# A change to a kernel

A Trainium2 kernel in Tile. Each change is traced through the code before it is run; then its result is given, and at the end why.

## The inputs

From the reference program:

~~~python
D_MODEL = 1024
BATCH = 1
SEQ = 256
DEPTH = 2
DEC_BATCH = 1
DEC_SEQ = 1024
PAST_LEN = 256
GRID_W = 64
EPS = 1e-6
H_A = 8
Q_LORA = 256
KV_LORA = 128
NOPE = 64
ROPE = 32
V_A = 64
D_A = H_A * V_A
ROPE_FREQ = ROPE // 4
ROPE_THETA = 10000.0
Q_BLOCK = 128
H_B = 4
DK_B = 128
DV_B = 128
D_B = H_B * DV_B
CONV_K = 3
CHUNK = 64
D_MIX = D_A + D_B
IN_SIZES = (Q_LORA, KV_LORA, ROPE, D_A, H_B * DK_B, H_B * DK_B, H_B * DV_B, D_B, 2 * H_B, 2 * H_B)
IN_DIM = Q_LORA + KV_LORA + ROPE + D_A + 2 * H_B * DK_B + H_B * DV_B + D_B + 4 * H_B
kernel_name = "hybrid_mla_gdn_diffusion_step"
F32 = jnp.float32
_drawn_inputs = setup_inputs
def setup_inputs(seed: int = 0) -> dict:
    key = jax.random.key(seed)
    ks = jax.random.split(key, 24)
    nrm = lambda k, shape, s: jax.random.normal(k, shape, F32) * s
    dt = jnp.exp(jax.random.uniform(ks[20], (DEPTH, 2, H_B), F32, np.log(1e-3), np.log(1e-1)))
    return {
        "x_prompt": nrm(ks[0], (BATCH, SEQ, D_MODEL), 1.0),
        "x_sample": nrm(ks[1], (DEC_BATCH, DEC_SEQ, D_MODEL), 1.0),
        "cache_ckv": nrm(ks[2], (DEC_BATCH, DEPTH, PAST_LEN, KV_LORA), 1.0),
        "cache_kpe": nrm(ks[3], (DEC_BATCH, DEPTH, PAST_LEN, ROPE), 1.0),
        "state_gdn": nrm(ks[4], (DEC_BATCH, DEPTH, 2, H_B, DK_B, DV_B), 0.1),
        "c": nrm(ks[5], (DEC_BATCH, D_MODEL), 1.0),
        "c_ctx": nrm(ks[6], (D_MODEL,), 1.0),
        "norm_w": 1.0 + nrm(ks[7], (DEPTH, D_MODEL), 0.02),
        "w_ada": nrm(ks[8], (DEPTH, D_MODEL, 3 * D_MODEL), D_MODEL ** -0.5),
        "b_ada": nrm(ks[9], (DEPTH, 3 * D_MODEL), 0.02),
        "w_in": nrm(ks[10], (DEPTH, D_MODEL, IN_DIM), D_MODEL ** -0.5),
        "q_a_norm": 1.0 + nrm(ks[11], (DEPTH, Q_LORA), 0.02),
        "w_qb": nrm(ks[12], (DEPTH, Q_LORA, H_A * (NOPE + ROPE)), Q_LORA ** -0.5),
        "kv_a_norm": 1.0 + nrm(ks[13], (DEPTH, KV_LORA), 0.02),
        "w_kvb": nrm(ks[14], (DEPTH, KV_LORA, H_A * (NOPE + V_A)), KV_LORA ** -0.5),
        "conv_w": nrm(ks[15], (DEPTH, CONV_K, 3 * H_B * DK_B), CONV_K ** -0.5),
        "a_log": jnp.log(jax.random.uniform(ks[16], (DEPTH, 2, H_B), F32, 1.0, 16.0)),
        "dt_bias": dt + jnp.log(-jnp.expm1(-dt)),
        "o_norm": 1.0 + nrm(ks[17], (DEPTH, DV_B), 0.02),
        "w_out": nrm(ks[18], (DEPTH, D_MIX, D_MODEL), D_MIX ** -0.5),
        "final_norm": 1.0 + nrm(ks[19], (D_MODEL,), 0.02),
    }
def setup_inputs(seed=0):
    import zlib
    import numpy as np
    out = dict(_drawn_inputs(seed))
    spreads = {}
    factors = {'cache_ckv': 4.987,
     'cache_kpe': 8.0,
     'q_a_norm': 8.0,
     'o_norm': 6.249,
     'final_norm': 2.829}
    for name, (base, spread) in spreads.items():
        noise = np.random.default_rng([zlib.crc32(name.encode()), seed]).standard_normal(out[name].shape)
        drawn = base * np.exp(spread * noise) if base else spread * noise
        out[name] = __import__('jax').numpy.asarray(drawn.astype(out[name].dtype))
    for name, factor in factors.items():
        out[name] = (out[name] * factor).astype(out[name].dtype)
    return out
~~~

## The kernel

This version passes the check below. Parts that the changes do not touch are left out, as marked.

~~~python
from collections import deque
from contextlib import ExitStack, contextmanager
import numpy as np
import concourse.bass as bass
from concourse import mybir
F32 = mybir.dt.float32
F32R = mybir.dt.float32r
AF = mybir.ActivationFunctionType
ALU = mybir.AluOpType
AX = mybir.AxisListType
PSUM = bass.MemoryType.PSUM
DRAM = bass.MemoryType.DRAM
P = 128
DM = 1024
KD = DM // P
SEQ = 256
NS = 1024
T = SEQ + NS
NT = T // P
PAST = 256
NK = T + PAST
DEPTH = 2
HA = 8
HB = 4
GW = 64
EPS = 1e-6
SCALE = 96.0 ** -0.5
BLK = ((0, 256), (256, 512), (768, 512))
TP = T + 2
NEG = -1e30
XB = 6
WB = 8
TAIL = 6
ORDER = 'misc k0 q0 v0 l0 l1 gb0 lk ga0 k1 q1 v1 k2 q2 v2 k3 q3 v3 gb1 gb2 gb3 ga1 ga2 ga3'
PR = dict(ada=2.2, w=2.5, e=2.4, load=2.3, s=1, g=2, p=2.1, kp=2.2, q2=2.2, lat=1, oa=2.45, rope=2.44, prep0=3, prep=3, vv=3, main=4, fin=2, ex=4, red=3, red0=3, prec=5, ldc=4.5, mm=5, fc=1)
VADD = (3, 7, 11)
VLAST = 1
VWO = 0
PMB = 2
PACE = (0, 0, 0, 1, 2, 3, 4, 4, 5, 6, 7)
def coff(c):
    return c * P + (2 if c >= 2 else 0)
class Thread:
    def __init__(self, prio, gen, t):
        self.prio, self.gen, self.t = prio, gen, t
        self.q, self.wait = deque(), None
class Sched:
    CODE = {"PE": 0, "S": 1, "V": 2, "G": 3, "D": 4}
    LAT = (
# ... lines 50 to 55 left out
    WINDOW, IDLE = 3413, 1000
    clk, wr, rd, pred, hist, pending = {}, {}, {}, {}, {}, {}
    banks = []
    active = None
    bw = 0.0
    spin = None
    busy = deque()
    seq = 0
    half = False
    psum = set()
    def __init__(self):
        self.th = []
        self.flags = set()
        self.t = 0.0
    def add(self, prio, gen):
        Sched.push(lambda: self.th.append(Thread(prio, gen, self.t)))
    def flag(self, name):
        Sched.push(lambda: self.flags.add(name))
    @staticmethod
    def push(f):
        if Sched.active is None:
            f()
        else:
            Sched.active.q.append(f)
    def run(self):
        while self.th:
            best = None
            for t in self.th:
                if t.q:
                    op = t.q[0]
                    if not isinstance(op, Op):
                        r = 0.0
                    elif op.blocker():
                        continue
                    else:
                        r = op.start()
                elif t.wait is None or t.wait in self.flags:
                    r = t.t
                elif t.wait == "bank" and Sched.banks:
                    r = max(t.t, min(Sched.banks))
                else:
                    continue
                if best is None or (r, t.prio) < best[:2]:
                    best = (r, t.prio, t)
            assert best, [(t.gen, t.wait) for t in self.th]
            r, _, t = best
            if t.q:
                if isinstance(t.q[0], Op):
                    self.t = t.t = max(t.t, r)
                Sched.step(t)
                while t.q and isinstance(t.q[0], Op) and t.q[0].half and not t.q[0].blocker():
                    Sched.step(t)
                continue
# ... lines 109 to 116 left out
            self.th = [x for x in self.th if x.q or x.wait != "end"]
            if t.wait == "end" and t.q:
                t.gen, t.wait = iter(()), None
    @contextmanager
    def side(self, prio):
        th, old = Thread(prio, iter(()), self.t), Sched.active
        self.th.append(th)
        Sched.active = th
        yield
        Sched.active = old
    @staticmethod
    def force(op):
        while op in op.thread.q:
            b = op.thread.q[0]
            b = b.blocker() if isinstance(b, Op) else None
            if b:
                Sched.force(b)
            else:
                Sched.step(op.thread)
    @staticmethod
    def step(t):
        op = t.q.popleft()
        if isinstance(op, Op):
            op.emit()
        else:
            op()
    @staticmethod
    def keep_warm(s):
        c = Sched.clk.get("PE", 0.0)
        while Sched.busy and Sched.busy[0][1] < s - Sched.WINDOW:
            Sched.busy.popleft()
        gap = s - c
        idle = max(0, c - max(s - Sched.WINDOW, 0)) - sum(b - max(a, s - Sched.WINDOW) for a, b in Sched.busy)
        n = int((gap - max(150, Sched.IDLE - idle)) / 214)
        for _ in range(n):
            Sched.spin()
        if n > 0:
            Sched.busy.append((c, c + 214 * n))
    @staticmethod
    def after(x, eng):
        return (x >> 3) + Sched.LAT[x & 7][eng] if x else 0
    @staticmethod
    def span(x):
        sh = [int(q) for q in x.tensor.shape]
        n = int(np.prod(sh))
        dram = x.space == DRAM
        row = n if dram else n // sh[0]
        g = 1 if x.space == PSUM else min(max(row // 64, 1), 64)
        if x.space == PSUM:
            Sched.psum.add(x.name)
        if x.name not in Sched.wr:
            Sched.wr[x.name], Sched.rd[x.name] = [0] * (4 * g + 1), [0] * (4 * g + 1)
        ap = [(int(a), int(b)) for a, b in x.ap]
        lo = int(x.offset) % row
        hi = min(lo + sum(a * (b - 1) for a, b in (ap if dram else ap[1:])), row - 1)
        if x.space == PSUM:
            lo, hi = 0, row - 1
        p0 = 0 if dram else int(x.start_partition())
        q0, q1 = (0, 0) if dram else (p0 // 32, (p0 + int(x.shape[0]) - 1) // 32)
        return x.name, [(q * g + lo * g // row, q * g + hi * g // row + 1) for q in range(q0, q1 + 1)]
class Op:
    def __init__(self, call, eng, ns, outs, ins):
        self.call, self.eng, self.ns = call, eng, ns
        self.outs, self.ins = [Sched.span(x) for x in outs], [Sched.span(x) for x in ins]
        self.thread = Sched.active
        self.half = outs[0].start_partition() if eng == "PE" and int(outs[0].shape[0]) <= 64 else None
        self.names = {n for n, _ in self.outs}
        Sched.seq += 1
        self.seq = Sched.seq
        for n, _ in self.outs + self.ins:
            Sched.pending.setdefault(n, []).append(self)
    def blocker(self):
        for n, _ in self.outs:
            for y in Sched.pending[n]:
                if y.seq < self.seq and y.thread is not self.thread:
                    return y
        for n, _ in self.ins:
            for y in Sched.pending[n]:
                if y.seq < self.seq and y.thread is not self.thread and n in y.names:
                    return y
    def start(self):
        s, g = Sched.clk.get(self.eng, 0.0), self.eng
        for n, sp in self.ins:
            for a, b in sp:
                s = max(s, Sched.after(max(Sched.wr[n][a:b]), g))
            if n in Sched.psum:
                x = max(Sched.rd[n])
                if x & 7 != Sched.CODE[g]:
                    s = max(s, Sched.after(x, g))
        for n, sp in self.outs:
            for a, b in sp:
                for x in (Sched.rd, Sched.wr) if g not in ("PE", "D") else (Sched.rd,):
                    x = max(x[n][a:b])
                    if x & 7 != Sched.CODE[g]:
                        s = max(s, Sched.after(x, g))
            p = Sched.pred.get(n)
            if isinstance(p, str):
                s = max(s, Sched.after(max(Sched.wr[p]), g), Sched.after(max(Sched.rd[p]), g))
            elif p is not None:
                s = max(s, p)
        return s
    def emit(self):
        s = self.start()
        if self.eng == "PE":
            if self.half:
                self.ns = 20
            elif Sched.half and self.half is None:
                s += 85
            Sched.half = self.half is not None
        e = s + self.ns
        if self.eng == "PE":
            Sched.keep_warm(s)
            Sched.busy.append((s, e))
        if self.eng == "D":
            e = Sched.bw = max(s + 1100, Sched.bw) + self.ns
        Sched.clk[self.eng] = s + 450 if self.eng == "D" else e
        e = int(e) * 8 + Sched.CODE[self.eng]
        for n, sp in self.ins:
            r = Sched.rd[n]
            for a, b in sp:
                r[a:b] = [max(q, e) for q in r[a:b]]
        for n, sp in self.outs:
            w = Sched.wr[n]
            for a, b in sp:
                w[a:b] = [max(q, e) for q in w[a:b]]
            Sched.pred.pop(n, None)
        for n, _ in self.outs + self.ins:
            Sched.pending[n].remove(self)
        self.call()
class Eng:
    def __init__(self, eng, key):
        self.eng, self.key = eng, key
    def __getattr__(self, name):
        f = getattr(self.eng, name)
        def g(*a, **k):
            aps = [x for x in list(a[1:]) + list(k.values()) if hasattr(x, "start_partition")]
            acc = k.get("accum_out")
            outs = [a[0]] if acc is None else [a[0], acc]
            op = Op(lambda: f(*a, **k), self.key, self.ns(name, a, k, aps), outs, [x for x in aps if x is not acc])
            if Sched.active is None:
                op.emit()
            else:
                Sched.active.q.append(op)
        return g
    def ns(self, name, a, k, aps):
        size = lambda t: int(np.prod(t.shape[1:]))
        n = size(a[0])
        if self.key == "D":
            return int(np.prod(a[0].shape)) * 4 / 360
        if self.key == "PE":
            if name == "transpose":
                return 109
            if n == 1:
                return 214
            f = 0.4219 * (1 if a[2].dtype == F32R else 4)
            return f * max(n, min(int(a[1].shape[1]), 128))
        if name == "tensor_reduce":
            n = size(a[1])
        ptr = sum(size(x) == 1 for x in aps)
        if self.key == "S":
            return 51 + 0.8333 * n + 93 * ptr + 42 * (aps[0].space != PSUM)
        if self.key == "G":
            if k.get("op") == ALU.pow:
                return 300 + 165 * n
            if name == "memset":
                return 40 + 0.86 * n
            return 300 + 3 * n if name == "tensor_scalar" else 150 + 2.105 * n
        fast = name in ("tensor_copy", "tensor_scalar", "memset") and all(x.space != PSUM for x in aps)
        return 67 + n * (0.53 if fast else 6.3 if name == "reciprocal" else 1.045) + 61 * ptr
class Pool:
    def __init__(self, pool, bufs):
        self.pool, self.bufs, self.t0 = pool, bufs, Sched.clk.get("PE", 0.0)
    def tile(self, shape, dtype, tag=None, name=None, bufs=None):
        k = dict(name=name)
        p = self.t0
        if tag is not None:
            k["tag"] = tag
            h = Sched.hist.setdefault((id(self), tag), [])
            b = bufs or self.bufs
            if len(h) >= b:
                p = h[-b]
                while Sched.pending.get(p):
                    Sched.force(Sched.pending[p][0])
        if bufs is not None:
            k["bufs"] = bufs
        t = self.pool.tile(shape, dtype, **k)
        Sched.span(t)
        Sched.pred[t.name] = p
        if tag is not None:
            h.append(t.name)
        return t
def body(tc, I, O):
    nc = tc.nc
    ctx = ExitStack()
    ctx.enter_context(tc.manual_schedule())
    for d in (Sched.clk, Sched.wr, Sched.rd, Sched.pred, Sched.hist, Sched.pending):
        d.clear()
    Sched.banks, Sched.active, Sched.bw = [0.0] * 7, None, 0.0
    Sched.busy.clear()
    def open_pool(stack, name, bufs=1, **k):
        return Pool(stack.enter_context(tc.tile_pool(name=name, bufs=bufs, **k)), bufs)
    PE, V, S, G, SY = Eng(nc.tensor, "PE"), Eng(nc.vector, "V"), Eng(nc.scalar, "S"), Eng(nc.gpsimd, "G"), Eng(nc.sync, "D")
    GD = Eng(nc.gpsimd, "D")
    cp = open_pool(ctx, "cp")
    dp = open_pool(ctx, "dp", space=DRAM)
    pp = open_pool(ctx, "pp", bufs=7, space=PSUM)
    sp = open_pool(ctx, "sp", space=PSUM)
    def bank(name):
        yield "bank"
        Sched.banks.remove(min(Sched.banks))
        t = pp.pool.tile([P, 512], F32, tag="mm", name=name)
        Sched.span(t)
        return t
    def free(t):
        Sched.push(lambda: Sched.banks.append(Sched.after(max(Sched.wr[t.name] + Sched.rd[t.name]), "PE")))
    def const(name, shape):
        t = cp.tile(shape, F32, name=name)
        SY.dma_start(t, I[name])
        return t
    cvec = const("cvec", [P, 2, KD])
    ident = const("ident", [P, P])
    vecs = const("vecs", [P, DEPTH, 12])
    spare = sp.pool.tile([P, P], F32, name="spare")
    Sched.spin = lambda: nc.tensor.matmul(spare, ident, ident, start=True, stop=True)
    twos = cp.tile([P, 64], F32, name="twos")
    V.memset(twos, 2.0)
    pw = cp.tile([P, 2], F32, name="pw")
    V.memset(pw[:, 0:1], -0.5)
    V.memset(pw[:, 1:2], 0.5)
    epsb = cp.tile([P, 1], F32, name="epsb")
    V.memset(epsb, EPS)
    sc = cp.tile([P, KD, 2], F32, name="sc")
    S.activation(sc, cvec.rearrange("p c k -> p k c"), AF.Silu)
    bada = const("bada", [P, DEPTH, 3, KD])
    modG = cp.tile([P, DEPTH, KD, 2], F32, name="modG")
    modA = cp.tile([P, DEPTH, KD, 2], F32, name="modA")
    modB = cp.tile([P, DEPTH, KD, 2], F32, name="modB")
    tri, maskd, cwl = [cp.tile(sh, F32, name=nm) for nm, sh in (("tri", [P, 2, P]), ("maskd", [P, 2, P]), ("convw", [P, DEPTH, 12, 3]))]
    adt = cp.tile([P, DEPTH, 2, 8], F32, name="adt")
    cwh = cp.tile([P, DEPTH, 12, 3], F32, name="cwh")
    neg_ea = cp.tile([P, DEPTH, 8], F32, name="neg_ea")
    onw = cp.tile([P, DEPTH, 1], F32, name="onw")
    def late_const():
        for t, nm in ((cwl, "convw"), (tri, "tri"), (maskd, "maskd")):
            SY.dma_start(t, I[nm])
        SY.dma_start(adt.rearrange("p a b c -> p (a b c)"), I["adt"].to_broadcast([P, DEPTH * 16]))
    def late_math():
        V.tensor_scalar(cwh.rearrange("p a b c -> p (a b c)"), cwl.rearrange("p a b c -> p (a b c)"), 0.5, None, op0=ALU.mult)
        S.activation(neg_ea, adt[:, :, 0, :], AF.Exp)
        V.tensor_scalar(neg_ea, neg_ea, -1.0, None, op0=ALU.mult)
        V.tensor_scalar(onw, vecs[:, :, 11:12], 0.5, None, op0=ALU.mult)
    xs = dp.tile([T, DM], F32, name="xs")
    gates_d = dp.tile([8, P, T], F32, name="gates_d")
    qn_d = dp.tile([P, 2, T], F32, name="qn_d")
    ckv_d = dp.tile([P, T], F32, name="ckv_d")
    kpe_d = dp.tile([32, T], F32, name="kpe_d")
    qpe_d = dp.tile([2, P, T], F32, name="qpe_d")
    o_d = dp.tile([8, P, T], F32, name="o_d")
    gate_d = dp.tile([DEPTH, 2, DM], F32, name="gate_d")
    wz_d = [dp.tile([2, NT, P * P + P], F32, name=f"wz_d{i}") for i in range(2)]
    def rsqrt_act(out, in_, scale=1.0, bias=0.0):
        S.activation(out, in_, AF.Ln, scale=scale, bias=bias)
        S.activation(out, out, AF.Exp, scale=-0.5)
    def ada(l, s, half, load, msb):
        c0 = s * DM + half * 512
        pt = None
        for k in range(KD):
            w = yield from load(l, k, c0)
            if pt is None:
                pt = yield from bank("adap")
            for j in range(4):
                PE.matmul(pt[32 * j : 32 * j + 2, :P], sc[:, k, :], w[:, j * P : (j + 1) * P], start=(k == 0), stop=(k == KD - 1))
            yield 0
        for j in range(4):
            S.copy(msb[32 * j : 32 * j + 2, :], pt[32 * j : 32 * j + 2, :P])
        free(pt)
        yield 0
        pt = yield from bank("modtp")
        PE.transpose(pt[:, 0:P], msb, ident)
        yield 0
        tp = pt[:, 0:P].rearrange("p (j x) -> p j x", x=32)[:, :, 0:2]
        ks = slice(half * 4, half * 4 + 4)
        mod = (modB, modA, modG)[s][:, l, ks]
        V.tensor_tensor(mod, tp, bada[:, l, s, ks].unsqueeze(2).to_broadcast([P, 4, 2]), op=ALU.add)
        free(pt)
        if s == 1:
            V.scalar_tensor_tensor(mod, in0=mod, scalar=1.0, in1=vecs[:, l, ks].unsqueeze(2).to_broadcast([P, 4, 2]), op0=ALU.add, op1=ALU.mult)
        if s == 2 and half:
            for c in range(2):
                SY.dma_start(gate_d[l, c].rearrange("(k p) -> p k", p=P), modG[:, l, :, c])
    def norm_x(x, pool, s2=None):
        ss = pool.tile([P, 1], F32, tag="ss", name="ss", bufs=4)
        if s2 is None:
            junk = pool.tile([P, DM], mybir.dt.bfloat16, tag="junk", name="junk")
            S.activation(junk, x, AF.Square, accum_out=ss)
        else:
            V.tensor_tensor(ss, s2[:, 0:1], s2[:, 1:2], op=ALU.add)
        rs = pool.tile([P, 1], F32, tag="rs", name="rs", bufs=4)
        V.tensor_scalar(ss, ss, 1.0 / DM, EPS, op0=ALU.mult, op1=ALU.add)
        G.tensor_tensor(rs, ss, pw[:, 0:1], op=ALU.pow)
        return rs
    def emit_h(l, t, x, hh, hl, pool, s2):
        b = 0 if t < 2 else 1 if t < 6 else 2
# ... lines 420 to 422 left out
        xn = pool.tile([P, DM], F32, tag="xn", name="xn", bufs=1)
        V.tensor_scalar(xn, x, rs, None, op0=ALU.mult)
        yield 0
        for k0 in (0, 4):
            pt = yield from bank("htp")
            pv = pt.rearrange("p (a b) -> p a b", a=4)
            for i in range(4):
                PE.transpose(pv[:, i, :], xn[:, (k0 + i) * P : (k0 + i + 1) * P], ident)
            yield 0
            hf = pool.tile([P, 4, P], F32, tag="hf", name="hf", bufs=2)
# ... lines 433 to 444 left out
    def alloc_h(hh, hl):
        i = len(hh)
        for q, nm in ((hh, f"hh{i}"), (hl, f"hl{i}")):
            q.append(hp.tile([P, KD, BLK[i][1]], F32R, name=nm, tag=nm))
    carry = []
    def mixer(l, hhl):
# ... lines 451 to 453 left out
        wp = open_pool(ws, f"w{l}", bufs=1, side="right")
        wp.t0 = max(Sched.clk.get(e, 0.0) for e in "SVG")
        kqv_d = [dp.tile([3, P, TP], F32, name=f"kqv_d{l}_{h}") for h in range(HB)]
        ap = bp = None
        kp_d = [dp.tile([NT, 2, P, P], F32, name=f"kp_d{l}_{h}") for h in range(HB)]
        ai_d = [dp.tile([2, NT, 2 * P * P + P], F32, name=f"ai_d{l}_{h}") for h in range(HB)]
        fl = lambda t: t.rearrange("p a b c -> p (a b c)")
        thg = lambda: wp.tile([P, 512], F32, tag="thg", name="thg", bufs=2)
        st = lambda nm, sh=(P, 2, NT, HB): ap.tile(list(sh), F32, tag=nm, name=nm, bufs=1)
# ... lines 463 to 474 left out
        def rows(t, d, c0, m):
            n = int(t.shape[-1])
            a = n // P // P
            return t[d, c0 : c0 + m, : n - P].rearrange("c (p a q) -> p c a q", p=P, a=a)[:, :, 0, :]
        def open_gdn():
            nonlocal ap
            ap = open_pool(gs, f"a{l}", bufs=1)
            if l == 0:
                z = ap.tile([P, 4, 2, P], F32, tag="tt", name="zero", bufs=1)
                G.memset(z, 0.0)
                for w in wz_d:
                    for c0, m in groups:
                        for d in range(2):
                            SY.dma_start(rows(w, d, c0, m), z[:, :m, d])
            sd.flag("gdn")
        def init_thread():
            st = ExitStack()
            ip = open_pool(st, "init", bufs=1)
            xT = [ip.tile([P, KD, n], F32, tag=f"xT{i}", name=f"xT{i}", bufs=1) for i, (_, n) in enumerate(BLK)]
            msb = ip.tile([P, P], F32, tag="msb", name="msb", bufs=1)
            V.memset(msb, 0.0)
            xt, wq = {}, []
            def load_x(t):
                if t >= XB:
                    yield f"x{t-XB}"
                xt[t] = ip.tile([P, DM], F32, tag="x", name="x", bufs=XB)
                SY.dma_start(xt[t], I["x"][t * P : (t + 1) * P, :])
                sd.flag(f"lx{t}")
            def load_w(half, s):
                for k in range(KD):
                    i = len(wq)
                    if i >= WB:
                        yield f"wu{i-WB}"
                    w = ip.tile([P, 512], F32, tag="wada", name="wada", bufs=WB)
                    SY.dma_start(w, I["w_ada"][0, k * P : (k + 1) * P, s * DM + half * 512 : s * DM + half * 512 + 512])
                    wq.append(w)
                    sd.flag(f"lw{i}")
                    yield 0
            def loads():
                for t in range(2):
                    yield from load_x(t)
                yield from load_w(0, 0)
                yield from load_w(0, 1)
                for t in range(2, XB):
                    yield from load_x(t)
                late_const()
                for t in range(XB, NT):
                    yield from load_x(t)
                yield from load_w(1, 0)
                yield from load_w(1, 1)
            def ada_init():
                n = 0
                def get(l, k, c0):
                    nonlocal n
                    if k:
                        sd.flag(f"wu{n-1}")
                    yield f"lw{n}"
                    n += 1
                    return wq[n - 1]
                for half in range(2):
                    for s in range(2):
                        yield from ada(0, s, half, get, msb)
                        sd.flag(f"wu{n-1}")
                    sd.flag(f"mod{half}")
            def n_init():
                for t in range(NT):
                    yield f"lx{t}"
                    rs = norm_x(xt[t], ip)
                    yield 0
                    V.tensor_scalar(xt[t], xt[t], rs, None, op0=ALU.mult)
                    sd.flag(f"n{t}")
# ... lines 546 to 582 left out
        def load_thread(names):
# ... lines 584 to 586 left out
            for i0 in range(0, len(tl), 2):
                raws = []
                for qi, half in tl[i0 : i0 + 2]:
                    M = 80 if names[qi] == "misc" else P
                    raw = wp.tile([P, 4, M], F32, tag="wr", name="wr", bufs=2)
                    SY.dma_start(raw, srcs[names[qi]][:, 4 * half : 4 * half + 4, :])
                    raws.append(raw)
                for i, raw in enumerate(raws, i0):
                    qi, half = tl[i]
                    M = 80 if names[qi] == "misc" else P
                    if i >= 3:
                        yield "rel%d.%d" % tl[i - 3]
                    hi = wp.tile([P, 4, M], F32R, tag="wh", name="wh", bufs=3)
                    lo = wp.tile([P, 4, M], F32R, tag="wl", name="wl", bufs=3)
# ... lines 601 to 606 left out
        def evac_misc(b, c0, n, ps):
            if b == 0:
                st_["zm"] = wp.tile([80, T], F32, tag="z", name="zm", bufs=2)
            S.copy(st_["zm"][:, c0 : c0 + n], ps[:80, :n])
            if b == 2:
                sd.flag("misc")
        def evac_conv(j, h, b, c0, n, ps):
            if b == 0:
                zp = wp.tile([P, T + 4], F32, tag="z", name="zp_sb", bufs=2)
# ... lines 616 to 624 left out
            y = wp.tile([P, 520], F32, tag="yc", name="yc", bufs=2)[:, : e - a]
# ... lines 626 to 628 left out
            th = wp.tile([P, 520], F32, tag="thc", name="thc", bufs=1)
# ... lines 630 to 634 left out
        def evac_gate(i, b, c0, n, ps):
            th = thg()
            S.activation(th[:, :n], ps[:, :n], AF.Tanh, scale=0.5)
            V.scalar_tensor_tensor(th[:, :n], in0=th[:, :n], scalar=1.0, in1=ps[:, :n], op0=ALU.add, op1=ALU.mult)
            SY.dma_start(gates_d[i, :, c0 : c0 + n], th[:, :n])
            if b == 2:
                sd.flag(f"gate{i}")
        def evac_lat(nm, b, c0, n, ps):
            if b == 0:
                lraw[nm] = wp.tile([P, T], F32, tag="z", name=nm, bufs=2)
            S.copy(lraw[nm][:, c0 : c0 + n], ps[:, :n])
            if nm != "l0":
                sd.add(PR['lat'], lat_fin(nm, b, c0, n))
        def lat_fin(nm, b, c0, n):
            raws = [lraw["lk"]] if nm == "lk" else [lraw["l0"], lraw["l1"]]
            w, m = len(raws), n // P
            rc = wp.tile([P, 2, 4], F32, tag="rc", name="rc", bufs=2)
# ... lines 652 to 699 left out
        def e_thread():
            for i in range(3 * 24):
                yield f"ev{i}"
                cur, b, c0, n, ps = evq[i]
                evacs[cur](b, c0, n, ps)
                free(ps)
                yield 0
            sd.flag("evac")
        def ada_thread():
            yield "gdn"
            def load(l, k, c0):
                w = wp.tile([P, 512], F32, tag="wa", name="wa", bufs=1)
                SY.dma_start(w, I["w_ada"][l, k * P : (k + 1) * P, c0 : c0 + 512])
                yield 0
                return w
            msb = wp.tile([P, P], F32, tag="msb", name="msb", bufs=1)
# ... lines 716 to 720 left out
        def w_thread():
# ... lines 722 to 731 left out
            for qi, (cur, bl) in enumerate(steps):
# ... lines 733 to 740 left out
                for qj, halves in todo:
# ... lines 742 to 744 left out
                    M = 80 if cur == "misc" else P
# ... lines 746 to 773 left out
        def s_thread():
# ... lines 775 to 777 left out
            kro = ap.tile([32, T], F32, tag="vtok", name="kro", bufs=1)
            kt2 = ap.tile([64, NS], F32, tag="oT", name="kt2", bufs=1)
            tab = ap.tile([64, NS], F32, tag="ktok", name="tab", bufs=1)
            SY.dma_start(tab, I["tab"])
            mtok = ap.tile([P, NT, 80], F32, tag="bk0", name="mtok", bufs=1)
# ... lines 783 to 800 left out
            t3 = ap.tile([P, 3, 80], F32, tag="wtmp", name="t3", bufs=1)
# ... lines 802 to 850 left out
            grow = ap.tile([80, P], F32, tag="dm", name="grow", bufs=4)
            V.tensor_copy(grow, pr[:80, :P])
            free(pr)
            grow_d = dp.tile([2, NT, HB, P], F32, name=f"grow_d{l}")
# ... lines 855 to 857 left out
        def diag(t, d):
            x = t[d, 0:1]
            n = int(t.shape[-1])
            row = n // P - 1
            return bass.AP(x.tensor, int(x.offset), [[32 * row + 32, 4 * NT], [row, 32], [1, 32]])
        hd = {}
        def gram_thread(h):
# ... lines 865 to 873 left out
            kq = ap.tile([P, 2, TP], F32, tag="kq", name="kq", bufs=2)
            SY.dma_start(kq[:, 0, :], kqv_d[h][0])
            def load_rb(c):
                t = ap.tile([P, 2, P], F32, tag="rb", name="rb", bufs=3)
                SY.dma_start(t, grow_d[:, c, h, :].unsqueeze(0).to_broadcast([P, 2, P]))
                return t
# ... lines 880 to 885 left out
            ktok = ap.tile([P, NT, P], F32, tag="ktok", name="ktok", bufs=1)
            k2 = ap.tile([P, NT], F32, tag="k2", name="k2", bufs=3)
# ... lines 888 to 898 left out
            n2 = ap.tile([P, NT], F32, tag="n2", name="n2", bufs=3)
            V.tensor_scalar(n2, k2, EPS, None, op0=ALU.add)
            nn = ap.tile([P, NT], F32, tag="nn", name="nn", bufs=3)
            G.tensor_tensor(nn, n2, pw[:, 1:2].to_broadcast([P, NT]), op=ALU.pow)
            V.reciprocal(n2, n2)
            bp = ap.tile([P, 2, NT], F32, tag="bp", name="bp", bufs=3)
            kdb = ap.tile([P, 2, NT], F32, tag="kdb", name="kdb", bufs=3)
# ... lines 906 to 917 left out
            for c in range(NT + 1):
                if c < NT:
# ... lines 920 to 926 left out
                    for d in range(2):
                        dm = ap.tile([P, P], F32, tag="dm", name="dm", bufs=4)
# ... lines 929 to 931 left out
                if pend:
                    x, px, pdm, pbk = pend
                    ai = ap.tile([P, 2, 2, P], F32, tag="ai", name="ai", bufs=2)
# ... lines 935 to 941 left out
        def inv_thread(h):
# ... lines 943 to 945 left out
            braw = ap.tile([104, 32, 32], F32, tag="bk0", name="braw", bufs=1)
            blk = ap.tile([104, 32, 32], F32, tag="bk1", name="blk", bufs=1)
# ... lines 948 to 951 left out
            W = ap.tile([104, 32, 32], F32, tag="bk0", name="W", bufs=1)
# ... lines 953 to 955 left out
            for j in range(31):
                n = 31 - j
                tmp = ap.tile([104, 256], F32, tag="wtmp", name="wtmp", bufs=1)
# ... lines 959 to 963 left out
            WP = ap.tile([104, 32, 32], F32, tag="bk1", name="WP", bufs=1)
# ... lines 965 to 969 left out
            for c0, m in groups:
                yield 0
                tt = ap.tile([P, 2, 4, P], F32, tag="tt", name="tt", bufs=1)
                wd = ap.tile([P, 2, 4, P], F32, tag="wd", name="wd", bufs=1)
# ... lines 974 to 1009 left out
        def kp_thread(h, ktok, kdb):
            for c in range(NT):
                t = ap.tile([P, 2, P], F32, tag="kpt", name="kpt", bufs=2)
                for d in range(2):
                    G.tensor_scalar(t[:, d], ktok[:, c, :], kdb[:, d, c : c + 1], None, op0=ALU.mult)
                SY.dma_start(kp_d[h][c].rearrange("d p q -> p d q"), t)
                yield 0
            sd.flag(f"kp{h}")
        def q_thread(h, kq):
            q2 = ap.tile([P, NT], F32, tag="q2", name="q2", bufs=3)
# ... lines 1020 to 1032 left out
        def g_thread(h):
# ... lines 1034 to 1041 left out
            vt = ap.tile([P, TP], F32, tag="oT", name="vt", bufs=1)
            vtok = ap.tile([P, NT, P], F32, tag="vtok", name="vtok", bufs=1)
# ... lines 1044 to 1057 left out
            oT = ap.tile([P, NT, P], F32, tag="oT", name="oT", bufs=1)
# ... lines 1059 to 1061 left out
            for ci, (d, cs, samp) in enumerate(chains):
                state[ci] = None
                if samp:
                    state[ci] = ap.tile([P, P], F32, tag=f"S{ci}", name=f"S{ci}", bufs=2)
                    SY.dma_start(state[ci], I["state_gdn"][0, l, d, h])
            rec = {}
            def steps(n):
                return [(ci, d, cs[n], samp, n == len(cs) - 1) for ci, (d, cs, samp) in enumerate(chains) if n < len(cs) and cs[n] is not None]
            def load_rec(n):
                for ci, d, c, samp, last in steps(n):
                    ti = ap.tile([P, 2, P], F32, tag="ti", name="ti", bufs=6)
                    SY.dma_start(ti, ai_d[h][d, c, : 2 * P * P].rearrange("(p a q) -> p a q", p=P, a=2))
                    kp = None
                    if not (samp and last):
                        kp = ap.tile([P, P], F32, tag="kp", name="kp", bufs=6)
                        SY.dma_start(kp, kp_d[h][c, d])
                    rec[ci, n] = (ti, kp)
            load_rec(0)
            load_rec(1)
            for n in range(8):
# ... lines 1082 to 1085 left out
                ru = [ap.tile([P, 2, 2, P], F32, tag="ru", name="ru", bufs=2) for _ in range((len(act) + 1) // 2)]
# ... lines 1087 to 1117 left out
                for ci, d, c, samp, last in act:
                    if ci in kps:
                        s2 = ap.tile([P, P], F32, tag=f"S{min(ci, 2)}", name=f"S{ci}", bufs=2)
# ... lines 1121 to 1148 left out
            o2 = ap.tile([P, NT], F32, tag="o2", name="o2", bufs=2)
            for c in range(NT):
                jk = ap.tile([P, P], mybir.dt.bfloat16, tag="jk", name="jk", bufs=1)
# ... lines 1152 to 1158 left out
            for c0 in range(0, T, 256):
                pt = yield from bank("otp")
                gt = ap.tile([P, 256], F32, tag="kpt", name="gt", bufs=2)
# ... lines 1162 to 1168 left out
        Kt, Q, vvt, at = [], [], {}, {}
        def pe_rows(s):
# ... lines 1171 to 1173 left out
            ck = bp.tile([P, 2, 32], F32, tag="pe", name="ck", bufs=3) if s else at["ck"]
# ... lines 1175 to 1187 left out
        def open_attn():
            t1 = hp.tile([P, 4096], F32, tag="hh1", name="at1")
            t2 = hp.tile([P, 4096], F32R, tag="hl1", name="at2")
            t3 = hp.tile([P, 2048], F32R, tag="hh0", name="at3")
            t4 = hp.tile([P, 2048], F32, tag="hl0", name="at4")
# ... lines 1193 to 1216 left out
        def open_rest():
# ... lines 1218 to 1220 left out
            t5 = hp.tile([P, 4096], F32R, tag="hh2", name="at5")
            t6 = hp.tile([P, 4096], F32R, tag="hl2", name="at6")
            f6 = t6[:, NK:].bitcast(F32)
            at["ga"] = [f6[:, 0:640], f6[:, 640:1280]]
            at["ob"] = [bp.tile([P, 512], F32, tag=f"ob{i}", name=f"ob{i}") for i in range(2)]
            wv = at["wv"] = bp.tile([P, 512], F32, tag="wv", name="wv")
# ... lines 1227 to 1236 left out
        def rope():
# ... lines 1238 to 1240 left out
            cs_, sn = [wp.tile([P, T], F32, tag="z", name="rt", bufs=2)[:, 0:NS] for _ in range(2)]
            SY.dma_start(cs_, I["tabq"][0])
            SY.dma_start(sn, I["tabq"][1])
            for g in range(2):
                w = wp.tile([P, 520], F32, tag="thc", name="wpe", bufs=1)[:, 0:512].rearrange("p (a b) -> p a b", a=2)
                SY.dma_start(w, I["w_qpe"][l, g])
                yield 0
                for b, (c0, n) in enumerate(BLK):
# ... lines 1249 to 1255 left out
                    A = wp.tile([P, 520], F32, tag="yc", name="ra", bufs=2)[:, :n]
                    if b == 0:
                        S.copy(A, pts[0][:, :n])
                    else:
                        B = wp.tile([P, 520], F32, tag="yc", name="rb_", bufs=2)[:, :n]
# ... lines 1261 to 1268 left out
        def vproj(p):
# ... lines 1270 to 1272 left out
            vv = vvt[p] = bp.tile([P, NK // P, P], F32, tag="vv", name="vv", bufs=2)
# ... lines 1274 to 1282 left out
        def prep(h):
# ... lines 1284 to 1342 left out
            def pace(i):
                if h:
                    yield f"m{h-1}.{PACE[i]}"
# ... lines 1346 to 1366 left out
            md = dp.tile([1, T], F32, name=f"mx_d{l}_{h}")
# ... lines 1368 to 1371 left out
        def main(h):
# ... lines 1373 to 1387 left out
            for kts, c0, n, g0 in ((range(0, 2), 0, P, 0), (range(2, NK // P), SEQ, 512, P)):
                po = yield from bank("po")
                def pv(kt, pe):
                    for x in range(2):
                        PE.matmul(po[64 * x : 64 * x + 64, :n], vv[:, kt, rows], pe[:, x, :n], start=(kt == kts[0]), stop=(kt == kts[-1]))
                prev = acc = None
                for kt in kts:
                    if kts[0]:
                        sd.flag(f"m{h}.{kt-2}")
                    if acc is None:
                        pe = acc = bp.tile([P, 2, 512], F32, tag="pe0", name="pe0", bufs=2)
                    else:
                        pe = bp.tile([P, 2, 512], F32, tag="pe", name="pe", bufs=3)
# ... lines 1401 to 1423 left out
                (V if VLAST else G).tensor_tensor(acc[:, :, :n], acc[:, :, :n], prev[1][:, :, :n], op=ALU.add)
                sd.add(PR['fin'], finish(h, po, acc, n // P, c0, n, ga[:, g0 : g0 + n]))
                yield 0
            sd.flag(f"main{h}")
        def finish(h, po, acc, m, c0, n, ga):
# ... lines 1429 to 1447 left out
            sd.flag(f"ga{h}.{c0}")
            nfin.append(c0)
            if nfin.count(c0) == HA:
                sd.flag(f"attn{c0}")
        def pre_c():
# ... lines 1453 to 1458 left out
            for e in range(8):
                hi = cw.tile([P, DM], F32R, tag=f"woh{e}", name=f"woh{e}")
                lo = cw.tile([P, DM], F32R, tag=f"wol{e}", name=f"wol{e}")
                wo.append((hi, lo))
                for hf in range(2):
                    raw = cx.tile([P, 512], F32, tag="wor", name="wor", bufs=8)
                    sl = slice(hf * 512, hf * 512 + 512)
                    SY.dma_start(raw, I["w_out"][l, e * P : (e + 1) * P, sl])
                    wor.append((hi[:, sl], lo[:, sl], raw))
                    yield 0
                    if len(wor) >= 8:
# ... lines 1470 to 1477 left out
            for t in range(2):
                sq[t] = c0.tile([P, 2], F32, tag=f"sq{t}", name="sq")
# ... lines 1480 to 1482 left out
        def split_wo(w, e):
            hi, lo, raw = w
            S.copy(hi, raw)
            (V if len(wor) % 2 < VWO else G).tensor_tensor(lo, raw, hi.bitcast(F32), op=ALU.subtract)
        def open_c():
            yield "attn0"
            yield f"attn{SEQ}"
            bs.close()
            pc = cc_[1] = open_pool(ps_, f"c{l}", bufs=1, side="right")
            if l == DEPTH - 1:
                cc_["fn"] = hp.tile([P, DM], F32, tag="hh0", name="fn")
                SY.dma_start(cc_["fn"], I["final_norm"].to_broadcast([P, DM]))
            load_gate(2, pc)
            sd.flag("C")
            if l < DEPTH - 1:
                sd.add(6, next_w())
        def load_c():
            for t in range(NT):
                if t == 1:
# ... lines 1502 to 1504 left out
                    m1 = hp.tile([P, 4, DM], F32, tag="hh1", name="m1")
                    n1 = hp.tile([P, 2, 8, P], F32R, tag="hl1", name="n1")
                    x, of, cc_["tm"] = m1[:, 0], m1[:, 1].rearrange("p (a b) -> p a b", a=8), m1[:, 2]
                elif t == 2:
                    yield "tm0"
                    yield "C"
                if t >= 3:
                    yield f"fin{t-3}"
                if t != 1:
                    x = cc_[0 if t % 3 == 0 else 1].tile([P, DM], F32, tag="x", name="x", bufs=1 if t % 3 == 0 else 2)
# ... lines 1515 to 1518 left out
                if t != 1:
                    of = pool.tile([P, 8, P], F32, tag="of", name="of")
# ... lines 1521 to 1525 left out
                else:
                    oh = pool.tile([P, 8, P], F32R, tag="oh", name="oh")
                    ol = pool.tile([P, 8, P], F32R, tag="ol", name="ol")
# ... lines 1529 to 1533 left out
        def load_gate(t, pool):
            gb[t] = pool.tile([P, DM], F32, tag="gbc", name="gbc", bufs=1)
            SY.dma_start(gb[t], gate_d[l, t // 2 : t // 2 + 1, :].to_broadcast([P, DM]))
        def fin(t):
            x = xt[t]
            yield "C"
            pool = cc_[1]
            if l < DEPTH - 1:
                if t in (0, 2, 6):
                    if t:
                        yield f"fin{t-1}"
                    alloc_h(*nxt)
                SY.dma_start(xs[t * P : (t + 1) * P, :], x)
                yield 0
                yield from emit_h(l + 1, t, x, nxt[0], nxt[1], pool, s2[t])
                sd.flag(f"fin{t}")
            else:
                rs = norm_x(x, pool, s2[t])
                yield 0
                y = pool.tile([P, DM], F32, tag="hf", name="y", bufs=2)
                dst = O["y_prompt"][0, t * P : (t + 1) * P, :] if t < 2 else O["y_sample"][0, (t - 2) * P : (t - 1) * P, :]
                for hf in range(2):
                    sl = slice(hf * 512, hf * 512 + 512)
                    V.scalar_tensor_tensor(y[:, sl], in0=x[:, sl], scalar=rs, in1=cc_["fn"][:, sl], op0=ALU.mult, op1=ALU.mult)
                    SY.dma_start(dst[:, sl], y[:, sl])
                sd.flag(f"fin{t}")
        def mm_thread():
            for t in range(NT):
# ... lines 1562 to 1564 left out
                if t < 2:
                    s2[t], jk = sq[t], cc_[0].tile([P, 512], mybir.dt.bfloat16, tag="jk", name="jk")
                else:
                    s2[t], jk = [cc_[1].tile([P, n], d, tag=f"s{n}", name=f"s{n}", bufs=3 if n == 2 else 1) for n, d in ((2, F32), (512, mybir.dt.bfloat16))]
                for hf in range(2):
                    pt = yield from bank("wop")
                    cs = slice(hf * 512, hf * 512 + 512)
                    for e in range(8):
                        for i, (a, w) in enumerate(((oh, wo[e][0]), (oh, wo[e][1]), (ol, wo[e][0]))):
                            PE.matmul(pt, a[:, e, :], w[:, cs], start=(e == 0 and i == 0), stop=(e == 7 and i == 2))
                        yield 0
                    if t == 1:
                        tm = cc_["tm"][:, cs]
                    elif t:
                        tm = cc_[1].tile([P, 512], F32, tag="tm", name="tm", bufs=2)
                    else:
                        tm = cc_[0].tile([P, 512], F32, tag="of", name="tm0")
                    with sd.side(1):
# ... lines 1583 to 1586 left out
                        if hf:
                            sd.add(PR['fc'], fin(t))
                    if not t and hf:
                        sd.flag("tm0")
                sd.flag(f"mm{t}")
        def next_w():
            yield "ld8"
            raw = cc_[0].tile([P, KD, 80], F32, tag="of", name="nraw")
            SY.dma_start(raw, I["w_misc"][l + 1])
            yield "mm8"
            hi, lo = [cc_[0].tile([P, KD, 80], F32R, tag=f"o{i}", name=f"nw{i}") for i in "hl"]
# ... lines 1598 to 1600 left out
            for b, (c0, n) in enumerate(BLK):
                yield f"fin{(1, 5, 9)[b]}"
                ps = yield from bank("zp")
                for k in range(KD):
                    for i, (a, hx) in enumerate(((hi, nxt[0]), (hi, nxt[1]), (lo, nxt[0]))):
                        PE.matmul(ps[:80, :n], a[:, k, :], hx[b][:, k, :], start=(k == 0 and i == 0), stop=(k == KD - 1 and i == 2))
                    yield 0
                carry.append((b, ps))
        cs, ps_ = ExitStack(), ExitStack()
        wo, nfin, nxt, cc_, xt, ot, gb, s2, sq = [], [], ([], []), {}, {}, {}, {}, {}, {}
# ... lines 1611 to 1625 left out
        cs.close()
        return nxt
    hhl = ([], [])
    for _ in BLK:
# ... lines 1630 to 1633 left out
_OUTS = {
# ... lines 1635 to 1640 left out
def layout(inp):
    A = {k: np.asarray(v) for k, v in inp.items()}
    f = np.float32
    R = {}
    R["x"] = np.concatenate([A["x_prompt"][0], A["x_sample"][0]], axis=0)
    sw = np.arange(32).reshape(2, 2, 8)[:, ::-1, :].reshape(32)
    w = A["w_in"]
    tiles = [w[:, :, i * P : (i + 1) * P] for i in range(3)]
    off = dict(ga=416, q=928, k=1440, v=1952, gb=2464, ab=2976)
    for h in range(HB):
        for nm in ("k", "q", "v"):
            tiles.append(w[:, :, off[nm] + h * P : off[nm] + (h + 1) * P])
    for nm in ("ga", "gb"):
        for i in range(4):
            tiles.append(w[:, :, off[nm] + i * P : off[nm] + (i + 1) * P])
    R["w_main"] = np.stack([t.reshape(DEPTH, KD, P, P).transpose(0, 2, 1, 3) for t in tiles], axis=1)
    kp = w[:, :, 384:416]
    misc = np.concatenate([kp, kp[:, :, sw], w[:, :, 2976:2992]], axis=2)
    R["w_misc"] = misc.reshape(DEPTH, KD, P, 80).transpose(0, 2, 1, 3)
    wq = A["w_qb"].reshape(DEPTH, 2, P, HA, 96)
    pe = wq[..., 64:].reshape(DEPTH, 2, P, 2, 4, 32)
    pe = np.concatenate([pe.reshape(DEPTH, 2, P, 2, P), pe[..., sw].reshape(DEPTH, 2, P, 2, P)], axis=-1)
    R["w_qpe"] = pe.transpose(0, 3, 2, 1, 4)
    wkv = A["w_kvb"].reshape(DEPTH, P, HA, 128)
    R["w_hd"] = np.concatenate([wq[..., :64].transpose(0, 3, 2, 1, 4), wkv[..., :64].transpose(0, 2, 1, 3)[:, :, :, None]], axis=3)
    R["w_v"] = wkv[..., 64:].reshape(DEPTH, P, 512)
    cw = A["conv_w"].reshape(DEPTH, 3, 3, HB, P)
    cw = cw[:, :, [1, 0, 2]]
    R["convw"] = cw.transpose(4, 0, 3, 2, 1).reshape(P, DEPTH, 12, 3)
    col = lambda v, n: v.reshape(DEPTH, n, P).transpose(2, 0, 1)
    R["vecs"] = np.concatenate([col(A["norm_w"], 8), col(A["q_a_norm"], 2), col(A["kv_a_norm"], 1), col(A["o_norm"], 1)], axis=2)
    R["bada"] = A["b_ada"].reshape(DEPTH, 3, KD, P).transpose(3, 0, 1, 2)
    R["cvec"] = np.stack([A["c_ctx"].reshape(KD, P).T, A["c"][0].reshape(KD, P).T], axis=1)
    R["adt"] = np.stack([A["a_log"].reshape(DEPTH, 8), A["dt_bias"].reshape(DEPTH, 8)], axis=1).reshape(1, -1)
    R["final_norm"] = A["final_norm"].reshape(1, DM)
# ... lines 1676 to 1691 left out
def kernel(**inputs):
    import concourse.bacc as bacc
    import concourse.tile as tile
    from concourse.bass_utils import run_bass_kernel_spmd
    arrays = layout(inputs)
    nc = bacc.Bacc("TRN2", target_bir_lowering=False, num_devices=1)
    ins = {k: nc.dram_tensor("in_" + k, v.shape, F32, kind="ExternalInput").ap() for k, v in arrays.items()}
    outs = {k: nc.dram_tensor("out_" + k, s, F32, kind="ExternalOutput").ap() for k, s in _OUTS.items()}
    with tile.TileContext(nc) as tc:
        body(tc, ins, outs)
    r = run_bass_kernel_spmd(nc, [{"in_" + k: v for k, v in arrays.items()}], core_ids=[0])
    return tuple(r.results[0]["out_" + k] for k in _OUTS)
~~~

## The check

Each version is built for the chip and then run in the instruction-level simulator with its race detector on. The run must end, and the outputs must be finite and agree with the reference within bounds. A version can fail by a data race, a semaphore race, a deadlock, NaN or inf, wrong values, a read of memory that it has not written, or a refusal by the build. The simulator fills memory that was never written with NaN and refuses most reads of bytes that still belong to an earlier tile. Tile gives a tile its slot at its first write; tiles of one tag take their slots in the order in which the code first writes them, while other ready work may be reordered; a deadlock over slots is found when the kernel is built. The race detector takes semaphore waits and drains, with what follows from them, as order. Queue order serves between TensorE's matmuls and transposes, except in the row-tile case below; on another engine it does not order a compute instruction's write after an earlier compute instruction's read, whatever the distance. It also counts as data races, when nothing orders them, two engines on one PSUM bank and 32-partition quadrant, reads included; two matmuls from different row tiles of one tiling mode into one bank and quadrant; and two Pool instructions in which different Q7 cores both read or both write the same 16 partitions, the cores being counted from each operand's start partition. A wait on an engine's compute instruction covers its earlier compute instructions. Most reads of SBUF or PSUM bytes last written under another tensor's name are refused, padding included.

## Change 1, to the kernel above

~~~diff
--- before.py
+++ after.py
@@ -61,7 +61,7 @@
     spin = None
     busy = deque()
     seq = 0
-    half = False
+    half = None
     psum = set()
     def __init__(self):
         self.th = []
@@ -180,6 +180,7 @@
         self.outs, self.ins = [Sched.span(x) for x in outs], [Sched.span(x) for x in ins]
         self.thread = Sched.active
         self.half = outs[0].start_partition() if eng == "PE" and int(outs[0].shape[0]) <= 64 else None
+        self.issue = 450
         self.names = {n for n, _ in self.outs}
         Sched.seq += 1
         self.seq = Sched.seq
@@ -196,6 +197,8 @@
                     return y
     def start(self):
         s, g = Sched.clk.get(self.eng, 0.0), self.eng
+        if g == "PE" and (self.half is None) != (Sched.half is None):
+            s += 92 if Sched.half is None else 200
         for n, sp in self.ins:
             for a, b in sp:
                 s = max(s, Sched.after(max(Sched.wr[n][a:b]), g))
@@ -218,18 +221,18 @@
     def emit(self):
         s = self.start()
         if self.eng == "PE":
-            if self.half:
-                self.ns = 20
-            elif Sched.half and self.half is None:
-                s += 85
-            Sched.half = self.half is not None
+            n = self.outs[0][0]
+            if self.half is not None:
+                if Sched.half not in (None, (n, self.half)) and Sched.half[0] == n:
+                    self.ns = 8
+            Sched.half = None if self.half is None else (n, self.half)
         e = s + self.ns
         if self.eng == "PE":
             Sched.keep_warm(s)
             Sched.busy.append((s, e))
         if self.eng == "D":
             e = Sched.bw = max(s + 1100, Sched.bw) + self.ns
-        Sched.clk[self.eng] = s + 450 if self.eng == "D" else e
+        Sched.clk[self.eng] = s + self.issue if self.eng == "D" else e
         e = int(e) * 8 + Sched.CODE[self.eng]
         for n, sp in self.ins:
             r = Sched.rd[n]
@@ -253,23 +256,42 @@
             acc = k.get("accum_out")
             outs = [a[0]] if acc is None else [a[0], acc]
             op = Op(lambda: f(*a, **k), self.key, self.ns(name, a, k, aps), outs, [x for x in aps if x is not acc])
+            if self.key == "D":
+                op.issue = max(450, self.descriptors(a[0], a[1])[0])
             if Sched.active is None:
                 op.emit()
             else:
                 Sched.active.q.append(op)
         return g
+    @staticmethod
+    def descriptors(o, i):
+        runs = []
+        for x in (o, i):
+            r = 1
+            for a, b in reversed([(int(a), int(b)) for a, b in x.ap][0 if x.space == DRAM else 1 :]):
+                if a != r and b != 1:
+                    break
+                r *= b
+            runs.append(r)
+        n = int(np.prod(o.shape))
+        r = min(*runs, n)
+        return n // r, 4 * r
     def ns(self, name, a, k, aps):
         size = lambda t: int(np.prod(t.shape[1:]))
         n = size(a[0])
         if self.key == "D":
-            return int(np.prod(a[0].shape)) * 4 / 360
+            m, b = self.descriptors(a[0], a[1])
+            return m * (160 if b < 16 else 8 + b / 26 + (9 if b < 512 else 0)) / 16
         if self.key == "PE":
             if name == "transpose":
                 return 109
             if n == 1:
                 return 214
-            f = 0.4219 * (1 if a[2].dtype == F32R else 4)
-            return f * max(n, min(int(a[1].shape[1]), 128))
+            if a[2].dtype == F32R:
+                return 0.4545 * max(n, 128)
+            if int(a[0].shape[0]) <= 32 and n < 128:
+                return 0.84 * n
+            return 1.676 * max(n, min(int(a[1].shape[1]), 128))
         if name == "tensor_reduce":
             n = size(a[1])
         ptr = sum(size(x) == 1 for x in aps)
@@ -402,8 +424,12 @@
         if s == 1:
             V.scalar_tensor_tensor(mod, in0=mod, scalar=1.0, in1=vecs[:, l, ks].unsqueeze(2).to_broadcast([P, 4, 2]), op0=ALU.add, op1=ALU.mult)
         if s == 2 and half:
-            for c in range(2):
-                SY.dma_start(gate_d[l, c].rearrange("(k p) -> p k", p=P), modG[:, l, :, c])
+            yield 0
+            pt = yield from bank("modtp")
+            PE.transpose(pt[0 : 2 * KD, 0:P], modG[:, l].rearrange("p k c -> p (k c)"), ident)
+            S.copy(msb[0 : 2 * KD, :], pt[0 : 2 * KD, 0:P])
+            free(pt)
+            SY.dma_start(gate_d[l].rearrange("c (k p) -> k c p", p=P), msb[0 : 2 * KD, :])
     def norm_x(x, pool, s2=None):
         ss = pool.tile([P, 1], F32, tag="ss", name="ss", bufs=4)
         if s2 is None:
~~~

### Trace

1. The hunks in order.
- `half = None`: class state of `Sched`, Python only.
- `self.issue = 450`: new field on `Op`.
- `start`: adds 92 or 200 ns to a PE op's estimate.
- `emit`: `Sched.half` becomes `None` or `(n, self.half)`; the DMA queue clock advances by `self.issue`.
- `Eng.__getattr__`: for key "D", `op.issue` comes from `descriptors`.
- `descriptors`, `ns`: new cost estimates for DMA and matmul.
- `ada`, branch `s == 2 and half`: two DMAs from `modG` are replaced by a second `bank("modtp")` (pool `pp`, tag "mm"), a transpose into `pt[0:16, 0:128]`, a copy into `msb[0:16, :]`, `free(pt)` and one DMA into `gate_d[l]`, shape [2, 1024].

2. Can the cost code raise an exception? On the first half op, `Sched.half not in (None, (n, self.half))` is false while `Sched.half` is `None`, so `Sched.half[0]` is not evaluated. `Sched.half` is only ever `None` or a tuple. `descriptors` by hand for the `ident` load: the SBUF side has free dim [1, 128], r = 128; the DRAM side [[128,128],[1,128]] merges to 16384; n = 16384, r = 128, result (128, 512). For a broadcast with step 0, `a != r and b != 1` breaks the loop with r at least 1, so `n // r` never divides by zero. `max(450, 128)` gives 450.

3. Can new estimates break order? They change only which thread `run` steps next. `blocker` holds an op back behind any earlier op (`y.seq < self.seq`) of another thread that touches its outputs or writes its inputs, and within a thread the deque keeps order. Flags are pushed through the same queue. Tile derives semaphores from the emitted accesses. Slot reuse is guarded by `while Sched.pending.get(p): Sched.force(...)` in `Pool.tile`. None of these depends on `ns`. The body of `run` that advances generators is left out.

4. Banks. `Sched.banks = [0.0] * 7` matches `bufs=7` of `pp`. The branch comes after `free(pt)` of the second bank, then takes one and frees it after the copy, so `ada` holds at most one bank at a time, as before. `free` is queued behind `S.copy` in the same thread, so the bank returns to the list only after its reader is emitted. The new tile has TensorE as writer and ScalarE as reader of the same bytes, a read-after-write that Tile orders with a semaphore.

5. The transpose operands. `modG` is [128, 2, 8, 2]; `modG[:, l]` is [128, 8, 2] with steps (2, 1), so "(k c)" merges into 16 contiguous columns at offset 16*l. Input [128, 16] in SBUF, output [16, 128] fp32 in PSUM from partition 0, identity [128, 128]. The Trainium skill's page "PSUM — Partial Sum Buffer" states that a transpose writes the input dtype uncast; fp32 into an F32 tile fits, and its warning about paired slots concerns 1- and 2-byte elements only. Row r = 2k + c of the output holds `modG[:, l, k, c]`. Neighbours on TensorE: matmuls of other threads and the `spare` matmuls go to other PSUM tiles, and the contraction uses all 128 rows, so no row tile is involved.

6. Who writes `modG[:, l]` first? `mod = (modB, modA, modG)[s][:, l, ks]` with `ks` = 0:4 for half 0 and 4:8 for half 1, under the name `modG`. The branch runs with half = 1, right after the `V.tensor_tensor(mod, ...)` for ks = 4:8. The loop of `ada_thread` that calls half 0 is left out. The removed DMAs read `modG[:, l, :, 0]` and `modG[:, l, :, 1]` at this same point, which together are the same 16 columns, so the bytes read and the point of reading are unchanged.

7. Does overwriting `msb[0:16]` spoil a later call? The previous reader is `PE.transpose(pt[:, 0:P], msb, ident)`, earlier in the thread; Tile orders the copy after it. A later `ada` call rewrites rows 0:2, 32:34, 64:66, 96:98; of these the DMA reads only rows 0:2, and there the rewrite is a write-after-read tracked on the same tile. Rows 2..15 keep gate values. They transpose into columns 2..15 of `pt`, and `tp = ...rearrange("p (j x) -> p j x", x=32)[:, :, 0:2]` reads only columns 0:2, 32:34, 64:66, 96:98. The left-over values are finite and unread. `S.copy` reads PSUM partitions 0..15, exactly those the transpose wrote.

8. The new DMA. Source `msb[0:16, :]` is [16, 128]: partition r, 128 contiguous fp32. Destination `gate_d[l].rearrange("c (k p) -> k c p", p=P)` is [8, 2, 128] with steps (128, 1024, 1). Both hold 2048 elements. In linear order destination element (k, c, p) is number (2k + c)*128 + p, which is source row 2k + c, column p. First: k = 0, c = 0 takes row 0 to `gate_d[l, 0, 0:128]`. Middle: k = 3, c = 1 takes row 7 to `gate_d[l, 1, 384:512]`. Last: k = 7, c = 1 takes row 15 to `gate_d[l, 1, 896:1024]`, highest offset 7*128 + 1024 + 127 = 2047. The old code wrote `gate_d[l, c, k*128 + p] = modG[p, l, k, c]`; this mapping gives the same values, each element named once.

9. Is the shape pair legal? The two sides differ in rank: [8, 2, 128] against [16, 128]. The destination's k and c dims do not merge (steps 128 and 1024), so the match needs the source's 16 partitions paired with 8 x 2 runs of 128. The Trainium skill's page "DMA: Bandwidth & Descriptors" warns that an SBUF-side pattern whose later dim steps whole partitions mis-addresses. The source as written takes its partitions from dim 0 alone, with the blocking on the DRAM side, as that page advises. The same page chooses the engine count as a divisor of both slowest dims (8 and 16 give 8) and reports transfers whose sides are split differently, so the hardware allows unequal dims. Whether the builder accepts unequal ranks, the Trainium skill does not say; this point stays open.

10. Readers of `gate_d`. `load_gate` reads `gate_d[l, t // 2 : t // 2 + 1, :]`: row 0 for t = 0, row 1 for t = 2. The removed DMAs carried only dependencies on `modG` and `gate_d`. The new write is queued at the end of the same `ada` call; `load_gate(2, pc)` follows `yield "attn0"` and the second attention flag. The flag after the call in `ada_thread` and the t = 0 load are left out; a flag pushed after the call follows the DMA in the queue. The extra `yield 0` and bank wait only delay the thread.

11. Weighing. No SBUF tile is added, the bank count balances, and the printed lines show no certain fault. The riskiest new access is the DMA into `gate_d[l]`; its values are closed by "p k c -> p (k c)" matching "c (k p) -> k c p". The possible faults, in order met, are a refusal of the unequal shapes at build, then a scheduling stall from the new emission order. Neither follows from the printed code, so a pass is expected.

Verdict before the run: it passes the check (chance of passing: 72 in 100).

### Result

The version deadlocked.

~~~text
DeadlockException: Deadlock detected!
Tile xn_11190 (needed by I-11201, InstTensorScalarPtr from kernel.py::258) is waiting for a slot of tag 'xn' (without tag= or offset=, a tile's tag is its name) of pool 'c0' (bufs=1); all of that tag's slots are held by xn_11147.
Tile of_11295 (needed by I-11297, InstDMACopy from kernel.py::258) is waiting for a slot of tag 'of' (without tag= or offset=, a tile's tag is its name) of pool 'c00' (bufs=1); all of that tag's slots are held by of_11141.
If the tiles on a line above must be live at the same time, raise bufs= for their tag or give some of them another tag.
  line 1726, in kernel: with tile.TileContext(nc) as tc:
~~~

## Trying a fix

The first message line says that xn_11190, first written by I-11201, waits in pool c0, tag xn, bufs=1, for xn_11147. In `emit_h` that tile is written before `yield from bank("htp")`, and the transposes that read it are created afterwards, four per bank. `Pool.tile` forces only operations already pending, so another `fin` thread can emit the next xn write ahead of those later reads. `fin(0)` and `fin(1)` both wait for "C"; only t = 2 and 6 wait for the preceding `fin`. The altered estimates in `start`, `emit` and `ns` likely exposed this interleaving. The second line, of_11295 behind of_11141 in c00, is likely the jam behind it. A repair must finish each `fin` before the next allocates xn; waiting on its flag adds no SBUF and keeps the estimates.

~~~diff
--- before.py
+++ after.py
@@ -1566,7 +1566,7 @@
             pool = cc_[1]
             if l < DEPTH - 1:
+                if t:
+                    yield f"fin{t-1}"
                 if t in (0, 2, 6):
-                    if t:
-                        yield f"fin{t-1}"
                     alloc_h(*nxt)
                 SY.dma_start(xs[t * P : (t + 1) * P, :], x)
~~~

Each `fin` flag is queued behind that thread's transposes, so the next xn write is now emitted after all reads of the previous one. The waits run only from t to t-1 and start at 0, and `load_c` already needs `fin{t-3}`, so no cycle appears in the printed code. No tile or bank is added. The remaining risk is another interleaving in left-out lines or in layer 1, exposed by the new estimates. Chance of passing: 77 in 100.

The patched version passed the check.

The run confirms that ordering the `fin` threads removes the deadlock; it does not show which t met, and the patched version was not run on a chip. The patch cures the fault, but it also holds back the `xs` store and whatever `emit_h` does in its left-out lines before the `xn` write, which need not wait. "A repair must finish each `fin`" is too strong: the next `xn` write only has to follow the earlier tile's transposes.

## Why change 1 failed

The rule that decides the case comes from `Pool.tile` and `Op.__init__`: only operations already created can be forced ahead of a reused slot. A reader that its generator has yet to reach needs some other order, such as a flag, or it can be emitted behind the write that waits for it.

In the kernel before change 1 no printed line makes t = 1, 3, 4, 5, 7, 8 or 9 wait for `fin{t-1}`, and `load_c` waits only for `fin{t-3}`. The old estimates likely kept neighbouring `fin` threads apart.

On a chip. The build stops while the instructions are being ordered, so no program exists and nothing reaches a chip.

The trace in hindsight. Step 3 went wrong: "Slot reuse is guarded by `while Sched.pending.get(p): Sched.force(...)` in `Pool.tile`. None of these depends on `ns`." It assumed that every reader of the old tile is pending when the tag is reused. The same step's "They change only which thread `run` steps next" is also false, though harmless here: `keep_warm` emits a number of `spare` matmuls that it computes from the estimates.

No step visited `fin` or `emit_h`, whose printed lines show the single slot, the yields between write and transposes, and a wait for only two of ten values of t. Step 11 named "a scheduling stall from the new emission order" and then said that it did not follow from the printed code. The opening was printed, although whether it is hit depends on the estimates.

The other suspicion, a refusal of the `gate_d[l]` DMA, was no fault: the patched version keeps that DMA and passed. Step 9's support about sides "split differently" is not a trn2 measurement. The offsets of step 8 recount correctly.

To carry over. When a change alters the cost estimates of a scheduler that interleaves generator threads, list the tags allocated by code that several threads run, those with one slot first. For each, check that a flag or another explicit order, and not estimated timing, keeps the write that reuses a slot behind readers that are created after a yield.
